# A change to a kernel

A Trainium2 kernel in Tile. Each change is traced through the code before it is run; then its result is given, and at the end why.

## The inputs

From the reference program:

~~~python
D_MODEL = 1024
BATCH = 1
SEQ = 1024
DEPTH = 1
DEC_BATCH = 8
DEC_SEQ = 1
PAST_LEN = 8192
PAGE_SIZE = 128
N_MEM = 256
RWKV_HEAD = 64
RWKV_HEADS = D_MODEL // RWKV_HEAD
RWKV_WIDTH = RWKV_HEADS * RWKV_HEAD
DECAY_LORA = 64
AAA_LORA = 64
GATE_LORA = 128
RWKV_PROJ = 3 * RWKV_WIDTH + DECAY_LORA + AAA_LORA + GATE_LORA
GN_EPS = 64e-5
LRU_WIDTH = D_MODEL
LRU_BLOCKS = 16
LRU_BLOCK = LRU_WIDTH // LRU_BLOCKS
CONV_WIDTH = 4
LRU_C = 8.0
N_BRANCH = 2
PROJ_WIDTH = RWKV_PROJ + 2 * LRU_WIDTH + N_BRANCH * D_MODEL
XA_HEADS = 4
XA_HEAD = D_MODEL // XA_HEADS
D_FF = 2816
DN_ALPHA = (2.0 * DEPTH) ** 0.25
DN_BETA = (8.0 * DEPTH) ** -0.25
LN_EPS = 1e-5
kernel_name = "hybrid_rwkv7_rglru_gated_decoder_step"
F32 = jnp.float32
~~~

The reference program's inputs, by name, type and shape:

~~~text
x_prompt: float32 [1, 1024, 1024]
x_sample: float32 [8, 1, 1024]
mem_prompt: float32 [1, 256, 1024]
cache_mem_k: float32 [1, 8, 256, 4, 256]
cache_mem_v: float32 [1, 8, 256, 4, 256]
state_rwkv: float32 [1, 8, 16, 64, 64]
state_rwkv_shift: float32 [1, 8, 3328]
state_lru: float32 [1, 8, 1024]
state_conv: float32 [1, 8, 3, 1024]
ln_g: float32 [1, 4, 1024]
ln_b: float32 [1, 4, 1024]
ffn1_wi: float32 [1, 1024, 5632]
ffn1_wo: float32 [1, 2816, 1024]
ffn2_wi: float32 [1, 1024, 5632]
ffn2_wo: float32 [1, 2816, 1024]
w_in: float32 [1, 1024, 7424]
shift_mu: float32 [1, 3328]
decay_w0: float32 [1, 1024]
decay_w2: float32 [1, 64, 1024]
aaa_a0: float32 [1, 1024]
aaa_a2: float32 [1, 64, 1024]
gate_g2: float32 [1, 128, 1024]
k_k: float32 [1, 1024]
k_a: float32 [1, 1024]
r_k: float32 [1, 16, 64]
gn_g: float32 [1, 1024]
gn_b: float32 [1, 1024]
conv_w: float32 [1, 4, 1024]
conv_b: float32 [1, 1024]
lru_wr: float32 [1, 16, 64, 64]
lru_br: float32 [1, 1024]
lru_wi: float32 [1, 16, 64, 64]
lru_bi: float32 [1, 1024]
lru_lambda: float32 [1, 1024]
w_mix_out: float32 [1, 1024, 1024]
xa_wq: float32 [1, 1024, 1024]
xa_wk: float32 [1, 1024, 1024]
xa_wv: float32 [1, 1024, 1024]
xa_wo: float32 [1, 1024, 1024]
~~~

## The kernel

This version passes the check below. Parts that the changes do not touch are left out, as marked.

~~~python
import itertools
import math
from contextlib import ExitStack
from types import SimpleNamespace
import concourse.bass as bass
import concourse.tile as tile
from concourse import mybir
from concourse._compat import with_exitstack
F32 = mybir.dt.float32
F32R = mybir.dt.float32r
AF = mybir.ActivationFunctionType
ALU = mybir.AluOpType
PSUM = bass.MemoryType.PSUM
D = 1024
NP = 1024
NS = 8
NT = NP + NS
DFF = 2816
KT = D // 128
# ... lines 20 to 24 left out
CH3 = [(0, 344), (344, 344), (688, 344)]
# ... lines 26 to 63 left out
def more_weights(S, ctx, raw=3, hl=3):
    for seq, nm, n, x in (("rawseq", "wraw", 1, raw), ("hlseq", "whl", 3, hl)):
        xp = ctx.enter_context(S.tc.tile_pool(name="x" + nm, bufs=x))
        S.hlx = xp
        setattr(S, seq, itertools.cycle([xp] * x + [getattr(S, nm)] * n))
def raw_tile(S):
    return next(S.rawseq).tile([128, 2 * HN], F32, tag="raw", name="raw")
def split_half(S, src, nm="w", hp=None, view=lambda t: t, to=None):
    nc = S.nc
    raw = raw_tile(S)[:, :512]
    S.wdma.dma_start(out=view(raw), in_=src)
    if to is None:
        hp = hp or next(S.hlseq)
        to = [hp.tile([128, 512], F32R, tag=nm + x, name=nm + x) for x in "hl"]
    hi, lo = to
    nc.scalar.activation(out=hi, in_=raw, func=AF.Identity)
    nc.vector.tensor_tensor(out=lo, in0=raw, in1=hi.bitcast(F32), op=ALU.subtract)
    return hi, lo
def load_split(S, src, nm="w", hp=None):
    return [split_half(S, src[:, 512 * i:512 * i + 512], nm, hp) for i in range(2)]
def ahead(S, src):
    S.rawseq = itertools.cycle([S.wraw])
    S.ahead = load_split(S, src, hp=S.whl)
# ... lines 87 to 91 left out
    wh, wl = w
    nc.tensor.matmul(ps, wh, xh, start=first, stop=False)
    nc.tensor.matmul(ps, wh, xl, start=False, stop=False)
    nc.tensor.matmul(ps, wl, xh, start=False, stop=last)
def gemm_tile(S, ps, w, xh, xl, c0, n, kt=KT):
# ... lines 97 to 110 left out
def ln_finish(S, st, li, c0, n, final=None, keep=None):
    S.pend.append((c0, c0 + n))
    return ln_stream(S, st, li, c0, n, final, keep)
def ln_stream(S, st, li, c0, n, final, keep):
# ... lines 115 to 129 left out
    for k in range(KT):
        d = acc[:, k, c0:c0 + n]
        nc.vector.tensor_tensor(out=d, in0=d, in1=mu[:, :n], op=ALU.subtract)
        sq.append(S.lnp.tile([128, 344], F32, tag="lnq", name="lnq", bufs=3))
# ... lines 134 to 175 left out
class UpForms:
    def __init__(self, S, ctx):
        self.S = S
        pool = ctx.enter_context(S.tc.tile_pool(name="ft", bufs=1))
        self.T = {i: [pool.tile([128, 4, 2 * HN], F32R, name="T%d%s" % (i, x)) for x in "hl"] for i in (2, 3, 4)}
        self.tmp = ctx.enter_context(S.tc.tile_pool(name="ftt", bufs=2))
    def build(self):
        S = self.S
        nc, acc = S.nc, S.acc
        sub = lambda o, a, b, by=nc.vector: by.tensor_tensor(out=o, in0=a, in1=b, op=ALU.subtract)
        for p in range(2):
            yield from settled(S, 2 * HN * p, 2 * HN)
            N1, N2 = (slice(2 * HN * p + HN * i, 2 * HN * p + HN * i + HN) for i in range(2))
            N = slice(HN * p, HN * p + HN)
            to = lambda i, k: [t[:, k, N] for t in self.T[i]]
# ... lines 191 to 204 left out
        S = self.S
# ... lines 206 to 213 left out
        c0 = 2 * HN * p + HN * c
        return [t[:, r + k, c0:c0 + HN] for t in (self.S.HH, self.S.HL)]
def ffn(S, octx, wi, wo, li, src, pre=(), final=None, keep=None, after=None):
    nc, tc = S.nc, S.tc
    HID = S.dram.tile([JT, 128, NT], F32, name="HID%d" % li)
    with ExitStack() as ctx:
# ... lines 220 to 226 left out
        X = UpForms(S, uctx)
        tmp = pool(uctx, "ftmp", 2)
# ... lines 229 to 255 left out
        def left(j):
# ... lines 257 to 264 left out
            def parts(x):
                hp = next(S.hlseq)
                to = [hp.tile([128, 512], F32R, tag="w" + y, name="w" + y) for y in "hl"]
# ... lines 268 to 323 left out
        hd, wt = {}, {}
        S.hlseq = itertools.cycle([S.whl] * 2 + [S.hlx] * 2)
        def loads(js, to=None):
            for j in js:
                hd[j] = to() if to else (S.HH[:, j % KT, :], S.HL[:, j % KT, :])
                for p in range(2):
                    N = slice(2 * HN * p, 2 * HN * p + 2 * HN)
# ... lines 331 to 336 left out
        S.norms = Norms(S, octx)
        hlast = pool(ctx, "fhl", 3)
        xw = pool(ctx, "fwo", 5)
        S.hlseq = itertools.cycle([S.hlx] * 2 + [xw] * 2 + [S.whl] * 3 + [xw] * 3 + [S.hlx] * 2)
# ... lines 341 to 353 left out
        def down_last(js, ni, st):
            for m in range(KT):
                down_tile(js, m, ni, st)
                yield
        banks = itertools.cycle([ps])
        last = lambda: [hlast.tile([128, NT], F32R, tag="h" + x, name="h" + x) for x in "hl"]
        for g, js in enumerate(groups[:-1]):
            loads(groups[g + 1], last if g + 2 == len(groups) else None)
            for m in range(KT):
                for ni in range(3):
                    down_tile(js, m, ni)
            if 2 <= g < 6:
                for k in (2 * g - 4, 2 * g - 3):
                    for p in range(2):
                        a = S.acc[:, k, 2 * HN * p:2 * HN * p + 2 * HN]
                        x = raw_tile(S)
                        nc.sync.dma_start(out=x, in_=src[k, :, 2 * HN * p:2 * HN * p + 2 * HN])
# ... lines 371 to 374 left out
        for ni in range(3):
            st = SimpleNamespace()
            weave((down_last(groups[-1], ni, st), KT), *pre)
            pre = [(ln_finish(S, st, li, *CH3[ni], final, keep), LN_STEPS)]
    return pre
def setup(ctx, tc, I):
    nc = tc.nc
    S = SimpleNamespace(tc=tc, nc=nc, pend=[])
    S.const = ctx.enter_context(tc.tile_pool(name="const", bufs=1))
    S.hp = ctx.enter_context(tc.tile_pool(name="hp", bufs=1))
    S.wraw = ctx.enter_context(tc.tile_pool(name="wraw", bufs=1))
    S.whl = ctx.enter_context(tc.tile_pool(name="whl", bufs=3))
    S.wdma = nc.sync
    S.dram = ctx.enter_context(tc.tile_pool(name="dram", bufs=1, space=bass.MemoryType.DRAM))
    S.ones_d = S.const.tile([128, 128], F32, name="ones_d")
    nc.vector.memset(S.ones_d, 1.0 / D)
    S.lng = S.const.tile([128, 4, KT], F32, name="lng")
    S.lnb = S.const.tile([128, 4, KT], F32, name="lnb")
    nc.sync.dma_start(out=S.lng, in_=I["ln_g"])
    nc.sync.dma_start(out=S.lnb, in_=I["ln_b"])
    S.mhalf = S.const.tile([128, 8], F32, name="mhalf")
    nc.vector.memset(S.mhalf, -0.5)
    S.ident = S.const.tile([128, 128], F32, name="ident")
    nc.sync.dma_start(out=S.ident, in_=I["cst"][:, 0:128])
    S.HH = S.hp.tile([128, KT, NT], F32R, name="HH")
    S.HL = S.hp.tile([128, KT, NT], F32R, name="HL")
    return S
def load_x(S, xT, c0, n):
    nc = S.nc
    S.pend.append((c0, c0 + n))
    def stream():
        for k in range(KT):
# ... lines 407 to 409 left out
            nc.vector.tensor_tensor(out=S.HL[:, k, c0:c0 + n], in0=a, in1=S.HH[:, k, c0:c0 + n].bitcast(F32),
                                    op=ALU.subtract)
# ... lines 412 to 414 left out
class Norms:
    def __init__(self, S, ctx):
        self.ctx = ctx.enter_context(ExitStack())
        pool = lambda name, **k: self.ctx.enter_context(S.tc.tile_pool(name=name, side="right", **k))
        S.acc = pool("acc", bufs=1).tile([128, KT, NT], F32, name="acc")
        S.lnp = pool("lnp", bufs=1)
        ps = pool("lnps", bufs=2, space=PSUM)
        S.lnps = lambda: ps.tile([128, 512], F32, tag="ln", name="ln")
    def close(self):
# ... lines 424 to 432 stand in the diff
    STT = lambda o, a, s, b, op0, op1: nc.vector.scalar_tensor_tensor(out=o, in0=a, scalar=s, in1=b, op0=op0,
                                                                    op1=op1)
    TSC = lambda o, a, s1, s2, op0, op1: nc.vector.tensor_scalar(out=o, in0=a, scalar1=s1, scalar2=s2, op0=op0,
                                                               **({"op1": op1} if op1 is not None else {}))
    ACT = lambda o, a, f=AF.Identity, **kw: nc.scalar.activation(out=o, in_=a, func=f, **kw)
    half = (slice(0, 64), slice(64, 128))
    with ExitStack() as ctx:
        cp = ctx.enter_context(tc.tile_pool(name="mc", bufs=1))
        dr = ctx.enter_context(tc.tile_pool(name="mdr", bufs=2, space=DRAM))
# ... lines 442 to 444 left out
        psg = lambda n: pst("g", n, 2)
        psi = lambda n: pst("m", n, 1)
        psm = lambda n: pst("m", n, 1)
        pss = lambda n: pst("sc", n, 2)
# ... lines 449 to 454 left out
        for i, t in enumerate((mask, ones1, ones64)):
# ... lines 456 to 459 left out
        V = {nm: vec[:, i, :] for i, nm in enumerate(
            ("w0", "a0", "kk", "ka", "rk", "gng", "gnb", "cb", "br", "bi", "lam", "cw0", "cw1", "cw2", "cw3"))}
# ... lines 462 to 466 left out
        TSC(oka, V["ka"], -0.5, 1.0, ALU.mult, ALU.add)
        hv = {}
        for nm in ("w0", "a0", "ka", "br", "bi"):
            hv[nm] = cp.tile([128, 8], F32, name="h" + nm)
            TSC(hv[nm], V[nm], 0.5, None, ALU.mult, None)
# ... lines 472 to 474 left out
        ACT(sa, V["lam"], AF.Abs)
# ... lines 476 to 478 left out
        TTo(sa, sa, sb, ALU.mult)
        TTo(sb, sa, sa, ALU.mult)
        nc.vector.memset(sd, 1.0 / 17)
        for q in (15, 13, 11, 9, 7, 5, 3, 1):
            TTo(sd, sd, sb, ALU.mult)
            TSC(sd, sd, 1.0 / q, None, ALU.add, None)
        STT(sa, sa, 2.0, sd, ALU.mult, ALU.mult)
        TSC(sb, V["lam"], -1.0, 0.0, ALU.mult, ALU.max)
        TTo(sa, sa, sb, ALU.add)
        TSC(sp8, sa, 4.0, None, ALU.mult, None)
        TSC(nsp8, sa, -4.0, None, ALU.mult, None)
        shs = cp.tile([128, 26, 8], F32, name="shs")
        nc.sync.dma_start(out=shs, in_=I["shift"])
        lst = cp.tile([128, 8, 8], F32, name="lst")
        nc.sync.dma_start(out=lst, in_=I["lru"])
        cst = cp.tile([128, 8, 3, 8], F32, name="cst")
        nc.sync.dma_start(out=cst, in_=I["conv"])
        TTs = [cp.tile([128, 8, 64], F32, name="TT%d" % i) for i in range(2)]
# ... lines 497 to 513 stand in the diff
        def tiles(p):
            return ((p, GR, AF.Identity, 1.0), (8 + p, GK, AF.Identity, 1.0), (16 + p, GV, AF.Identity, 1.0),
                    (26 + p, GL, AF.Identity, 1.0), (34 + p, GE, AF.Gelu_apprx_tanh, 1.0), (50 + p, G1, AF.Tanh, 0.5),
                    (42 + p, G0, AF.Tanh, 0.5))
        def ends(p, early):
            for i in range(3 if early else 0):
                nc.sync.dma_start(out=O["shift"][:, 8 * i + p, :], in_=GD[p][:, i, NP - 1:NT])
            if not early:
# ... lines 522 to 539 stand in the diff
            ep_ = c2.enter_context(tc.tile_pool(name="lorae", bufs=2))
            lps = c2.enter_context(tc.tile_pool(name="lorap", bufs=6, space=PSUM))
            psl = lambda n: lps.tile([128, 512], F32, tag="g", name="g")[:, :n]
            R = [lp.tile([128, 1 + NT], F32, name="LR%d" % i) for i in range(2)]
            X = [lp.tile([128, NT], F32, name="LX%d" % i) for i in range(2)]
            L = [[lp.tile([128, NT], F32R, name="L%s%d" % (x, i)) for x in "HL"] for i in range(2)]
            def low_in(i, w, cs):
                for c0, n in cs:
                    q = psl(n)
                    yield from cols(w, c0, n, q)
                    ACT(R[i][:, 1 + c0:1 + c0 + n], q)
                    ACT(X[i][:, c0:c0 + n], q, scale=omu[:, 24 + i:25 + i])
            def first():
                w = [S.ahead] + [load_split(S, I["w_in"][mt]) for mt in (25, *(x[0] for x in tiles(0)[:2]))]
                for cs in ([c] for c in CH3):
                    for i in range(2):
                        yield from low_in(i, w[i], cs)
                    for i in range(2):
                        yield from project(0, *tiles(0)[i], w[2 + i], cs, psl, lp)
            def low_out():
                for i in range(2):
                    r, x, (xh, xl) = R[i], X[i], L[i]
                    m1 = mu[:, 24 + i:25 + i]
                    nc.vector.memset(r[:, 0:1], 0.0)
                    STT(x[:, 0:NP], r[:, 0:NP], m1, x[:, 0:NP], ALU.mult, ALU.add)
                    STT(x[:, NP:NT], shs[:, 24 + i, :], m1, x[:, NP:NT], ALU.mult, ALU.add)
                    nc.sync.dma_start(out=O["shift"][:, 24 + i, :], in_=r[:, NP:NT + 1])
# ... lines 567 to 571 left out
                    TTo(xl, x, xh.bitcast(F32), ALU.subtract)
                    yield
                    yield
                for p in range(S.npairs):
# ... lines 576 to 580 left out
                    TTo(ll, lw, lh.bitcast(F32), ALU.subtract)
                    for c0, n in CH3:
                        t = ep_.tile([128, 3, 344], F32, tag="t", name="t")[:, :, :n]
                        for i, (P_, x) in enumerate(((half[0], 0), (half[1], 0), (slice(0, 128), 1))):
# ... lines 585 to 593 left out
                        nc.sync.dma_start(out=GD[p][:, GZ:GA + 1, c0:c0 + n], in_=t[:, 0:2])
                        nc.sync.dma_start(out=GD[p][:, GG, c0:c0 + n], in_=t[:, 2])
                        yield
            def rest():
                for p, i in ((0, 2), (1, 0), (1, 1), (1, 2)):
                    x = tiles(p)[i]
                    yield from project(p, *x, load_split(S, I["w_in"][x[0]]), CH3, psl, lp)
                    if i == 2:
                        ends(p, True)
                ready.update((p, i) for p in range(2) for i in range(3))
# ... lines 604 to 616 stand in the diff
        def inv_norm(sq, ob, c, op, q, r, tag, wait=2):
            q = q.rearrange("p (t h) -> p t h", h=2)
            for t in range(2):
                nc.tensor.matmul(q[:, t, :], sq[:, 128 * t:128 * t + 128], ob, start=True, stop=True)
            v = tmp(tag, 4, 2)
            TSC(v, q.rearrange("p t h -> p (t h)"), c, None, op, None)
            nc.gpsimd.tensor_tensor(out=v, in0=v, in1=mhalf[:, 0:4], op=ALU.pow)
            ACT(sq.rearrange("p (g c) -> p g c", c=64), v.unsqueeze(2).to_broadcast([128, 4, 64]))
            for _ in range(wait):
# ... lines 626 to 631 left out
        def stage(U, i):
            p, n, P, st = U.p0 + i, U.n, Ps[U.p0 + i], U.st
            col = lambda t: t[:, p:p + 1]
            c0, w = NCW[n]
            assert all((p, j) in ready for j in range(3))
            R = ta.tile([128, 3, 265], F32, tag="R", name="R", bufs=1)
            if n == 0:
                nc.vector.memset(R[:, :, 0:1], 0.0)
                nc.sync.dma_start(out=R[:, :, 1:1 + w], in_=GD[p][:, 0:3, 0:w])
            else:
                nc.sync.dma_start(out=R[:, :, 0:1 + w], in_=GD[p][:, 0:3, c0 - 1:c0 + w])
            za = ta.tile([128, 2, 264], F32, tag="za", name="za", bufs=1)
            nc.sync.dma_start(out=za[:, :, :w], in_=GD[p][:, GZ:GA + 1, c0:c0 + w])
            xs = []
            for j in range(3):
                x = tmp("x%d" % j)[:, :w]
                mt = 8 * j + p
                ACT(x, R[:, j, 1:1 + w], scale=omu[:, mt:mt + 1])
                STT(x[:, 0:256], R[:, j, 0:256], mu[:, mt:mt + 1], x[:, 0:256], ALU.mult, ALU.add)
                if n == 3:
                    STT(x[:, 256:264], shs[:, mt, :], mu[:, mt:mt + 1], x[:, 256:264], ALU.mult, ALU.add)
                xs.append(x)
                yield
            xr, xk, xv = xs
            sg, a = za[:, 0, :w], za[:, 1, :w]
            ku, s2 = tmp("ku")[:, :w], tmp("s2")[:, :w]
            ACT(ku, xk, scale=col(V["kk"]))
            ACT(s2, ku, AF.Square)
            yield
            rs = yield from inv_norm(s2[:, 0:256], ob1, 1e-24, ALU.max, psm(4), lambda: psm(256), "ivs")
            ept = tmp("ep")
            va = ept[:, :w]
            if n == 3:
                P.sv = t1.tile([128, 6, 8], F32, tag="sv", name="sv", bufs=4)
                P.sg = t1.tile([128, 3, 8], F32, tag="sg", name="sg", bufs=4)
                nc.vector.tensor_copy(out=P.sv[:, 3, :], in_=ku[:, 256:264])
                nc.vector.tensor_copy(out=P.sv[:, 4, :], in_=a[:, 256:264])
            TTo(ku[:, 0:256], ku[:, 0:256], rs, ALU.mult)
            ACT(va, a, scale=col(hv["ka"]), bias=col(oka))
            TTo(xk, xk, va, ALU.mult)
            STT(a[:, 0:256], a[:, 0:256], 1.0, ku[:, 0:256], ALU.add, ALU.mult)
            yield
            STT(s2, xk, col(V["rk"]), xr, ALU.mult, ALU.mult)
# ... lines 675 to 685 stand in the diff
            nc.vector.tensor_tensor_scan(out=cs, data0=rst, data1=sg[:, 0:256], initial=0.0, op0=ALU.mult,
                                         op1=ALU.add)
            cs3 = c3(cs)
            nc.vector.tensor_copy(out=ref[:, 4 * n:4 * n + 4], in_=cs3[:, :, 31])
            TTo(cs3, cs3, ref[:, 4 * n:4 * n + 4].unsqueeze(2).to_broadcast([128, 4, 64]), ALU.subtract)
            nc.vector.tensor_copy(out=dend[:, 4 * n:4 * n + 4], in_=cs3[:, :, 63])
            if n == 3:
                for j, t in ((0, xr), (2, xk), (5, xv)):
                    nc.vector.tensor_copy(out=P.sv[:, j, :], in_=t[:, 256:264])
                ACT(P.sv[:, 1, :], sg[:, 256:264], AF.Exp, scale=-C0)
            yield
            sgm = sg[:, 0:256]
            TTo(sgm, cs, sgm, ALU.subtract)
            ACT(ep, cs, AF.Exp, scale=-C0)
            ACT(cs, cs, AF.Exp, scale=C0)
# ... lines 701 to 703 left out
            BN = ta.tile([128, 4, 3, 64], F32, tag="BN", name="BN")
            STT(AR[:, :, 0, :], c3(ku), -1.0, c3(sgm), ALU.mult, ALU.mult)
            TTo(AR[:, :, 1, :], c3(xr), c3(ep), ALU.mult)
            STT(BN[:, :, 0, :], c3(a), 0.5, c3(cs), ALU.mult, ALU.mult)
            TTo(BN[:, :, 1, :], c3(xk), c3(cs), ALU.mult)
            yield
            nc.gpsimd.tensor_copy(out=BN[64:128, :, 2, :], in_=BN[64:128, :, 0, :])
            SC, BK, QZ = [], [], U.QZ[:, i]
            bn = lambda h, c: BN[half[h], c, h:h + 2, :].rearrange("p x s -> p (x s)")
            q = [pss(512).rearrange("p (c t) -> p c t", t=128) for _ in range(2)]
            for c in range(4):
                for h in range(2):
                    nc.tensor.matmul(q[h][:, c, :], bn(h, c), AR[half[h], c, :, :].rearrange("p x s -> p (x s)"),
                                     start=True, stop=True)
            for h in range(2):
                sc = st.tile([128, 4, 128], F32, tag="SC%d" % h, name="SC%d" % h)
                TTo(sc, q[h], mask.unsqueeze(1).to_broadcast([128, 4, 128]), ALU.mult)
                for b in range(2):
                    r0 = 64 * h + 32 * b
                    nc.sync.dma_start(out=U.D1[b, h, 4 * i:4 * i + 4].rearrange("c s t -> s c t"),
                                      in_=sc[r0:r0 + 32, :, 32 * b:32 * b + 32])
                ACT(U.L21[64 * h:64 * h + 32, 4 * i:4 * i + 4, :], sc[64 * h:64 * h + 32, :, 32:64])
                SC.append(sc)
                yield
            q = [pss(256).rearrange("p (c t) -> p c t", t=64) for _ in range(2)]
            for c in range(4):
                for h in range(2):
                    nc.tensor.transpose(q[h][:, c, :], bn(h, c), ident[half[h], half[h]])
            for h in range(2):
                bk = st.tile([128, 4, 64], F32, tag="BK%d" % h, name="BK%d" % h)
                ACT(bk, q[h])
                BK.append(bk)
# ... lines 736 to 739 left out
            for c2 in range(2):
                for h in range(2):
                    ACT(QZ[half[1 - h], c2::2, h, :], q[half[c2], :, 64 * h:64 * h + 64])
            if n == 0:
                for h in range(2):
                    nc.vector.memset(QZ[half[h], 0, h, :], 0.0)
            U.AR.append(AR)
            U.SC.append(SC)
            U.BK.append(BK)
        def inverse(U):
            TT = U.TT
            iv = ta.tile([128, 32, 32], F32, tag="iv", name="iv")
# ... lines 752 to 754 left out
            tq = ta.tile([128, 8, 32], F32, tag="tq", name="tq")
            pr = ta.tile([128, 256], F32, tag="pr", name="pr")
            nc.sync.dma_start(out=tq, in_=I["cst"][:, 768:1024].rearrange("p (a b) -> p a b", b=32))
            for i in range(1, 32):
# ... lines 759 to 761 left out
                nc.vector.tensor_reduce(out=tq[:, 0:m, i], in_=pv, axis=mybir.AxisListType.X, op=ALU.add)
# ... lines 763 to 768 left out
            TB = ta.tile([128, 4, 32], F32, tag="TB", name="TB")
            for h in range(2):
                for b in range(2):
                    r0 = 64 * h + 32 * b
                    nc.sync.dma_start(out=TT[r0:r0 + 32, :, 32 * b:32 * b + 32], in_=D2[b, h].rearrange("c s i -> s c i"))
                    nc.sync.dma_start(out=TB[r0:r0 + 32], in_=D2[1, h, b::2].rearrange("c s i -> s c i"))
            for _ in range(17):
                yield
            TN = ta.tile([128, 8, 32], F32, tag="TN", name="TN")
            M1 = ta.tile([128, 256], F32, tag="pr", name="M1").rearrange("p (c s) -> p c s", s=64)
            q = psi(256).rearrange("p (c s) -> p c s", s=64)
            for h in range(2):
                B0 = slice(64 * h, 64 * h + 32)
                nc.vector.transpose(out=TN[B0], in_=TT[B0, :, 0:32])
                for c in range(0, 8, 2):
                    nc.tensor.matmul(q[half[h], c // 2, :], U.L21[B0, c:c + 2, :].rearrange("p c t -> p (c t)"),
                                     TN[B0, c:c + 2, :].rearrange("p c s -> p (c s)"), start=True, stop=True)
            yield
            TTo(M1, q, S.bd32.unsqueeze(1).to_broadcast([128, 4, 64]), ALU.mult)
            q = psi(128).rearrange("p (c s) -> p c s", s=32)
            for h in range(2):
                for c in range(4):
                    nc.tensor.matmul(q[half[h], c, :], M1[half[h], c, :], TB[half[h], c, :], start=True, stop=True)
            for h in range(2):
                for b in range(2):
                    r0 = 64 * h + 32 * b
                    ACT(TT[64 * h:64 * h + 32, b::2, 32:64], q[r0:r0 + 32])
            yield
            for i in range(2):
                for h in range(2):
                    ACT(U.SC[i][h][half[h], :, 0:64], U.AR[i][half[h], :, 0, :])
        def branch(p, n, P):
            col = lambda t: t[:, p:p + 1]
            c0, w = NCW[n]
            while (p, G1) not in ready:
                yield
            if n == 0:
                P.wg = ta.tile([128, 2, 128], F32, tag="wg", name="wg", bufs=2)
                nc.sync.dma_start(out=P.wg, in_=I["lruw"][p])
            wg = P.wg
            cb = tmp("cb", 267)
            if n == 0:
                nc.vector.memset(cb[:, 0:3], 0.0)
                nc.sync.dma_start(out=cb[:, 3:3 + w], in_=GD[p][:, GL, 0:w])
            else:
                nc.sync.dma_start(out=cb[:, 0:3 + w], in_=GD[p][:, GL, c0 - 3:c0 + w])
            ge = ta.tile([128, 2, 264], F32, tag="ge", name="ge")[:, :, :w]
            nc.sync.dma_start(out=ge, in_=GD[p][:, GE:G1 + 1, c0:c0 + w])
            xc = tmp("xc")[:, :w]
            ACT(xc, cb[:, 3:3 + w], scale=col(V["cw3"]), bias=col(V["cb"]))
            for j in range(3):
                STT(xc[:, 0:256], cb[:, j:j + 256], col(V["cw%d" % j]), xc[:, 0:256], ALU.mult, ALU.add)
                if n == 3:
                    STT(xc[:, 256:264], cst[:, p, j, :], col(V["cw%d" % j]), xc[:, 256:264], ALU.mult, ALU.add)
            yield
            gr, gi, th = tmp("gr")[:, :w], tmp("gi")[:, :w], tmp("cb", 267)[:, :w]
            for i, (g, b) in enumerate(((gr, "br"), (gi, "bi"))):
                q = psm(w)
                nc.tensor.matmul(q, wg[:, i, :], xc, start=True, stop=True)
                ACT(g, q, AF.Tanh, scale=0.5, bias=col(hv[b]))
                yield
            ACT(th, gr, AF.Tanh, scale=col(sp8), bias=col(sp8))
            ACT(gr, gr, AF.Exp, scale=col(nsp8), bias=col(nsp8))
            yield
            STT(gi, gi, 1.0, xc, ALU.add, ALU.mult)
            ACT(xc, gr, AF.Square)
            STT(th, xc, 1.0, th, ALU.add, ALU.mult)
# ... lines 836 to 844 stand in the diff
            P.hl = tmp("hl", 9, 4)
            if n == 3:
                TTo(hs[:, 256:264], gr[:, 256:264], lst[:, p, :], ALU.mult)
                TTo(hs[:, 256:264], hs[:, 256:264], gi[:, 256:264], ALU.add)
                nc.vector.tensor_copy(out=P.hl, in_=hs[:, 255:264])
                nc.sync.dma_start(out=O["lru"][:, p, :], in_=P.hl)
            else:
                nc.vector.tensor_copy(out=P.hl[:, 0:1], in_=hs[:, 255:256])
                P.hl = P.hl[:, 0:1]
# ... lines 854 to 860 stand in the diff
            ACT(S.HH[:, k, c0:c0 + n], e)
            TTo(S.HL[:, k, c0:c0 + n], e, S.HH[:, k, c0:c0 + n].bitcast(F32), ALU.subtract)
# ... lines 863 to 872 stand in the diff
            nc.tensor.matmul(Y, ones64, ysb, start=True, stop=True)
            TTo(ysb, ysb, Y, ALU.subtract)
            ACT(sq, ysb, AF.Square)
            yield
# ... lines 877 to 890 stand in the diff
            else:
                assert "h" in ready
                direct(p, 256 * n, 256, ysb)
        def chain(U, V):
            n = U.n
            TT = U.TT
            scl = tmp("scl", 8, 2).rearrange("p (i c) -> p i c", c=4)
            TTo(scl, U.dend[:, :, 4 * n:4 * n + 4], U.ref[:, :, 4 * n + 1:4 * n + 5], ALU.add)
            ACT(scl, scl, AF.Exp, scale=-C0)
            Y = pst("y", 512, 2)
            Yc = Y.rearrange("p (i c t) -> p i c t", c=4, t=64)
            both = list(itertools.product(range(2), range(2)))
            for c in range(4):
                QZ, SC, BK, AR = U.QZ, U.SC, U.BK, U.AR
                ch = psc(384).rearrange("p (x i t) -> p x i t", i=2, t=64)
                pw, pu, pz = (ch[:, x] for x in range(3))
                for i, h in both:
                    nc.tensor.matmul(pw[half[h], i], SC[i][h][:, c, 0:64], QZ[:, i, c, h, :], start=i == 0, stop=i == 1)
                wsb = tmp("wsb", 128, 2).rearrange("p (i t) -> p i t", t=64)
                nc.vector.tensor_copy(out=wsb, in_=pw)
                yield
                for i, h in both:
                    nc.tensor.matmul(pu[half[h], i], TT[half[h], 4 * i + c, :], wsb[half[h], i], start=i == 0, stop=i == 1)
                for i, h in both:
                    nc.tensor.matmul(Yc[half[h], i, c, :], QZ[half[h], i, c, h, :], AR[i][half[h], c, 1, :], start=i == 0,
                                     stop=False)
                for i, h in both:
                    nc.tensor.matmul(pz[half[h], i], ident[half[h], half[h]], QZ[half[h], i, c, h, :], start=i == 0,
                                     stop=False)
                nc.vector.tensor_copy(out=QZ[half[0], :, c, 0, :], in_=pu[half[0]])
                ACT(QZ[half[1], :, c, 1, :], pu[half[1]])
                yield
                for i, h in both:
                    nc.tensor.matmul(pz[half[h], i], BK[i][h][:, c, :], QZ[:, i, c, h, :], start=False, stop=i == 1)
                for i, h in both:
                    nc.tensor.matmul(Yc[half[h], i, c, :], QZ[:, i, c, h, :], SC[i][h][:, c, 64:128], start=False,
                                     stop=i == 1)
                if n == 3 and c == 3:
                    sf = tmp("sf", 128).rearrange("p (i t) -> p i t", t=64)
                    dst = [sf[half[h]] for h in range(2)]
                elif c == 3:
                    dst = [V.QZ[half[h], :, 0, h, :] for h in range(2)]
                else:
                    dst = [QZ[half[h], :, c + 1, h, :] for h in range(2)]
                for h in range(2):
                    TTo(dst[h], pz[half[h]], scl[half[h], :, c:c + 1].to_broadcast([64, 2, 64]), ALU.mult)
                if c < 3:
                    yield
            if n == 3:
                for i in range(2):
                    nc.sync.dma_start(out=O["prwkv"][U.p0 + i], in_=sf[:, i])
            yield itertools.chain(*(post(U.p0 + i, n, Y[:, 256 * i:256 * i + 256]) for i in range(2))), 14
        def samples_a(p, P):
            sv, sg = P.sv, P.sg
            nc.sync.dma_start(out=sg[:, 1, :], in_=GD[p][:, GG, NP:NT])
            v = tmp("v8", 8, 4, t1)
            ACT(v, sv[:, 3, :], AF.Square)
# ... lines 948 to 953 left out
            TTo(sv[:, 3, :], sv[:, 3, :], v, ALU.mult)
            STT(sv[:, 4, :], sv[:, 4, :], 1.0, sv[:, 3, :], ALU.add, ALU.mult)
            q = psm(128)[0:40]
            nc.tensor.transpose(q, sv[:, 0:5, :].rearrange("p j b -> p (j b)"), ident)
            s = tmp("gsq", 256)[0:40, 0:128]
            ACT(s, q)
            P.T3 = dr.tile([40, 128], F32, tag="T3", name="T3")
            nc.sync.dma_start(out=P.T3, in_=s)
        def samples_b(p, P):
            y, T3 = tmp("y8", 8, 4, t1), P.T3
            P.y8 = y
            sv = P.sv
# ... lines 966 to 1000 stand in the diff
            e0 = tmp("e0", 8, 4, t1)
            nc.sync.dma_start(out=e0, in_=GD[p][:, G0, NP:NT])
            while len(P.lm) < 4:
                yield
            v = tmp("w8", 8, 4, t1)
            q = psm(8)
            nc.tensor.matmul(q, ones64, y, start=True, stop=True)
            TTo(y, y, q, ALU.subtract)
            ACT(v, y, AF.Square)
# ... lines 1010 to 1013 left out
            nc.gpsimd.tensor_tensor(out=v, in0=v, in1=mhalf, op=ALU.pow)
            STT(sg[:, 1, :], e0, 1.0, sg[:, 1, :], ALU.add, ALU.mult)
            yield
            yield
            STT(y, y, col(V["gng"]), v, ALU.mult, ALU.mult)
            STT(y, y, col(V["gnb"]), sg[:, 0, :], ALU.add, ALU.add)
            STT(y, y, 0.5, sg[:, 1, :], ALU.mult, ALU.mult)
            STT(y, sg[:, 2, :], 0.5, y, ALU.mult, ALU.add)
            if p < S.npairs - 2:
                nc.sync.dma_start(out=MG[p, :, NP:NT], in_=y)
# ... lines 1024 to 1033 stand in the diff
                                      256 * j < c0 + n):
                            yield
                        e = tmp("ev", 344, 2)[:, :n]
                        nc.sync.dma_start(out=e, in_=MG[k, :, c0:c0 + n])
# ... lines 1038 to 1044 stand in the diff
        def out_last(n, w, st_, tags=(("g", 2),)):
            c0, n = NCW[n]
            tags = itertools.cycle(tags)
            nc.sync.dma_start(out=S.acc[:, :, c0:c0 + n], in_=HD[:, :, c0:c0 + n].rearrange("m p c -> p m c"))
            for m in range(KT):
                tag, bufs = next(tags)
                q = pst(tag, n, bufs)
                for i in range(2):
                    k = KT - 2 + i
                    mm3(nc, q, wblock(w[i], m), S.HH[:, k, c0:c0 + n], S.HL[:, k, c0:c0 + n], i == 0, i == 1)
# ... lines 1055 to 1058 left out
                STT(a, q, 1.0 / ALPHA, a, ALU.mult, ALU.add)
                ln_stat_step(S, st_, m, c0, n)
                yield
        S.bd32 = cp.tile([128, 64], F32, name="bd32")
        nc.sync.dma_start(out=S.bd32, in_=I["cst"][:, 1024:1088])
        Ps = []
        units = []
        def stage_unit(t):
            g, n = divmod(t, 4)
            U = SimpleNamespace(p0=2 * g, n=n, TT=TTs[t % 2], AR=[], SC=[], BK=[])
            if n == 0:
# ... lines 1070 to 1076 stand in the diff
            U.QZ = U.st.tile([128, 2, 4, 2, 64], F32, tag="QZ", name="QZ", bufs=bufs)
            U.L21 = ta.tile([128, 8, 32], F32, tag="L21", name="L21", bufs=2)
            U.D1 = dr.tile([2, 2, 8, 32, 32], F32, tag="D1", name="D1")
            units.append(U)
            for i in range(2):
                yield from stage(U, i)
            for i in range(2 if n == 3 else 0):
                yield from samples_a(U.p0 + i, Ps[U.p0 + i])
        def branches(ts):
            for t in ts:
                for i in range(2):
                    p = 2 * (t // 4) + i
                    yield from branch(p, t % 4, Ps[p])
        def part(g, n):
            yield from itertools.islice(g, n)
        def pairs_of(f, g):
# ... lines 1093 to 1099 stand in the diff
        for t in range(nu):
            g, n = divmod(t, 4)
            s = [(chain(units[t - 1], units[t]), 13)] if t else []
            s.append((inverse(units[t]), 52))
            if t + 1 < nu:
                s.append((stage_unit(t + 1), 40 if n == 2 else 34))
            to = nu if t == nu - 1 else t
            if to > nbr:
# ... lines 1108 to 1121 stand in the diff
                         view=lambda t: t.rearrange("p (m c) -> p m c", c=128)) for i in range(2)]
             for k in (KT - 2, KT - 1)]
        sts = [SimpleNamespace() for _ in NCW]
        norm = lambda n: (ln_finish(S, sts[n], 1, *NCW[n]), LN_STEPS)
        def early():
            for n in range(2):
                yield from out_last(n, w, sts[n])
                yield norm(n)
        kps = ctx.enter_context(tc.tile_pool(name="kps", bufs=1, space=PSUM))
        mem = memory_kv(S, ctx, I, O, lambda n: kps.tile([128, 512], F32, tag="kv", name="kv")[:, :n])
        weave((chain(units[-1], None), 45), (early(), 43), (part(mem, 35), 20))
# ... lines 1133 to 1138 left out
def memory_kv(S, ctx, I, O, psg):
    nc, tc = S.nc, S.tc
    S.KD = S.dram.tile([8, 128, 256], F32, name="KD")
    S.VD = S.dram.tile([2, 128, 1024], F32, name="VD")
    pool = ctx.enter_context(tc.tile_pool(name="kp", bufs=2))
    mp = ctx.enter_context(tc.tile_pool(name="kmp", bufs=1))
    mh, ml = (mp.tile([128, KT, 256], F32R, name=nm) for nm in ("memh", "meml"))
    for k in range(KT):
        t = pool.tile([128, 256], F32, tag="mi", name="mi")
        nc.sync.dma_start(out=t, in_=I["memT"][128 * k:128 * k + 128, :])
        nc.scalar.activation(out=mh[:, k], in_=t, func=AF.Identity)
        nc.vector.tensor_tensor(out=ml[:, k], in0=t, in1=mh[:, k].bitcast(F32), op=ALU.subtract)
        if k % 2:
            yield
    for m in range(8):
        w = load_split(S, I["wk"][m])
        q = psg(256)
        for k in range(KT):
            mm3(nc, q, wblock(w, k), mh[:, k], ml[:, k], k == 0, k == KT - 1)
            if k == 3:
                yield
        t = pool.tile([128, 256], F32, tag="mi", name="mo")
# ... lines 1161 to 1164 left out
    for c in range(4):
        q = psg(512).rearrange("p (t c) -> p t c", c=256)
        for kp in range(4):
            wh, wl = split_half(S, I["wv"][4 * c + kp])
            for k, t in itertools.product(range(2), range(2)):
                T, C = slice(128 * t, 128 * t + 128), slice(256 * k, 256 * k + 256)
                k = 2 * kp + k
                mm3(nc, q[:, t], (mh[:, k, T], ml[:, k, T]), wh[:, C], wl[:, C], k == 0 and t == 0, k == KT - 1 and t == 1)
            yield
        for i in range(2):
            t = pool.tile([128, 256], F32, tag="mi", name="vo")
            nc.scalar.activation(out=t, in_=q[:, i], func=AF.Identity)
            for to in (S.VD, O["mv"]):
                nc.sync.dma_start(out=to[i, :, 256 * c:256 * c + 256], in_=t)
        yield
def attention(S, I, li, pre, after, keep):
    nc, tc = S.nc, S.tc
    SCL = 1.0 / 16.0
    with ExitStack() as ctx:
        ps = ctx.enter_context(tc.tile_pool(name="aps", bufs=1, space=PSUM))
        more_weights(S, ctx, 1, 5)
        op = ctx.enter_context(tc.tile_pool(name="ao", bufs=5))
        qp = ctx.enter_context(tc.tile_pool(name="aq", bufs=4))
        dr = ctx.enter_context(tc.tile_pool(name="adr", bufs=2, space=bass.MemoryType.DRAM))
        kv = ctx.enter_context(tc.tile_pool(name="akv", bufs=2))
        t1 = ctx.enter_context(tc.tile_pool(name="at", bufs=1))
# ... lines 1191 to 1193 left out
        def split(h, l, src):
            nc.scalar.activation(out=h, in_=src, func=AF.Identity)
# ... lines 1196 to 1199 left out
        def softmax(s, np_, tag):
# ... lines 1201 to 1204 left out
            sm = t1.tile([128, 1], F32, tag="sm" + tag, name="sm", bufs=4)[0:np_]
# ... lines 1206 to 1233 left out
        def attend(h):
            (kh, vh), (kl, vl) = ((t[:, 0], t[:, 1]) for t in KV[h])
            for n in range(4):
                qh, ql = Q[h][n]
                ph, pl = (t1.tile([128, 2, 256], F32R, tag=x, name=x) for x in ("ph", "pl"))
                ps_ = []
                for t in range(2):
                    T = slice(128 * t, 128 * t + 128)
# ... lines 1242 to 1247 left out
                for t in range(2):
                    T = slice(128 * t, 128 * t + 128)
# ... lines 1250 to 1297 left out
        def down(hs, n, w, st=None, tags=(("g", 2),)):
# ... lines 1299 to 1352 left out
    S = setup(ctx, tc, I)
# ... lines 1354 to 1356 left out
    S.npairs = 8
    nc.sync.dma_start(out=O["conv2"], in_=I["conv"][:, :, 1:3, :])
    S.norms = Norms(S, ctx)
# ... lines 1360 to 1378 left out
    I = {}
# ... lines 1380 to 1384 left out
    I["w_in"] = mtiles(inp["w_in"][0])
    I["w_mix"] = mtiles(inp["w_mix_out"][0])
# ... lines 1387 to 1424 left out
def _unlayout(o):
# ... lines 1426 to 1436 left out
    sc = np.concatenate([c2, cv[3:][:, None]], 1)[None]
# ... lines 1438 to 1447 left out
    I = {k[3:-5]: nc.dram_tensor(k, v.shape, _mybir.dt.from_np(v.dtype), kind="ExternalInput").ap()
         for k, v in arrays.items()}
# ... lines 1450 to 1455 left out
~~~

## The check

Each version is built for the chip and then run in the instruction-level simulator with its race detector on. The run must end, and the outputs must be finite and agree with the reference within bounds. A version can fail by a data race, a semaphore race, a deadlock, NaN or inf, wrong values, a read of memory that it has not written, or a refusal by the build. The simulator fills memory that was never written with NaN and refuses most reads of bytes that still belong to an earlier tile. Tile gives a tile its slot at its first write; tiles of one tag take their slots in the order in which the code first writes them, while other ready work may be reordered; a deadlock over slots is found when the kernel is built.

## Change 1, to the kernel above

~~~diff
--- before.py
+++ after.py
@@ -424,9 +424,9 @@
         self.ctx.close()
 NCW = [(0, 256), (256, 256), (512, 256), (768, 264)]
 DRAM = bass.MemoryType.DRAM
-GR, GK, GV, GZ, GA, GL, GE, G1, G0, GG = range(10)
+GR, GK, GV, GZ, GA, GL, GE, G1, G0, GG, GB, GM = range(12)
 FILL = [42] * 11 + [37] * 5
-LATE = ("ev", "ref", "dend", "scl", "sm", "wsb", "sf", "ysb", "gsq", "ivc", "bv", "lm")
+LATE = ("ev", "ref", "dend", "scl", "sm", "wsb", "sf", "ysb", "gsq", "ivc", "lm")
 def mixer(octx, S, I, O, MG, HD, pre):
     nc, tc = S.nc, S.tc
     TTo = lambda o, a, b, op: nc.vector.tensor_tensor(out=o, in0=a, in1=b, op=op)
@@ -497,17 +497,19 @@
         for t in TTs:
             nc.gpsimd.memset(t, 0.0)
         FD = S.dram.tile([8, 128, NT], F32, name="FD")
-        GD = [S.dram.tile([128, 10, NT], F32, name="GD%d" % p) for p in range(8)]
+        GD = [S.dram.tile([128, 12, NT], F32, name="GD%d" % p) for p in range(8)]
         def cols(w, c0, n, q, kt=KT):
             yield from settled(S, c0, n)
             for k in range(kt):
                 mm3(nc, q, wblock(w, k), S.HH[:, k, c0:c0 + n], S.HL[:, k, c0:c0 + n], k == 0, k == kt - 1)
                 if k % 2:
                     yield
-        def project(p, mt, gi, func, sc, w, cs, psg, pool):
+        def project(p, mt, gi, func, sc, w, cs, psg, pool, then=None):
             for c0, n in cs:
                 q = psg(n)
                 yield from cols(w, c0, n, q)
+                if then and c0 < CH3[2][0]:
+                    then()
                 e = pool.tile([128, 344], F32, tag="ev", name="ev", bufs=2)[:, :n]
                 ACT(e, q, func, scale=sc)
                 nc.sync.dma_start(out=GD[p][:, gi, c0:c0 + n], in_=e)
@@ -522,18 +524,26 @@
                 nc.sync.dma_start(out=O["conv"][:, p, :], in_=GD[p][:, GL, NP - 3:NT])
         ready = set()
         def gemms():
+            todo = []
             for g in range(S.npairs // 2):
-                ps_ = (2 * g, 2 * g + 1)
-                for xs, early in (((0, 1, 2), True), ((3, 4, 5), False), ((6,), False)):
-                    if g or not early:
-                        for p in ps_:
-                            for x in (tiles(p)[i] for i in xs):
-                                yield from project(p, *x, load_split(S, I["w_in"][x[0]]), CH3, psg, t1)
-                                ready.add((p, x[1]))
-                            if 6 not in xs:
-                                ends(p, early)
+                for xs in ((0, 1, 2), (3, 4, 5), (6,)):
+                    if g or xs[0]:
+                        todo += [(p, tiles(p)[i], i) for p in (2 * g, 2 * g + 1) for i in xs]
+            src = [I["w_in"][x[0]] for _, x, _ in todo] + [I["w_mix"][m] for m in range(KT)]
+            W = [[] for _ in src]
+            queue = itertools.chain(((W[j], x[:, 512 * i:512 * i + 512]) for j, x in enumerate(src) for i in range(2)))
+            def load():
+                for to, x in itertools.islice(queue, 1):
+                    to.append(split_half(S, x))
+            load()
+            load()
+            for j, (p, x, i) in enumerate(todo):
+                yield from project(p, *x, W[j], CH3, psg, t1, load)
+                ready.add((p, x[1]))
+                if i in (2, 5):
+                    ends(p, i == 2)
             ready.add("h")
-            yield from out_proj()
+            yield from out_proj(W[len(todo):], load)
         with ExitStack() as c2:
             more_weights(S, c2, 3, 6)
             lp = c2.enter_context(tc.tile_pool(name="lora", bufs=1))
@@ -604,13 +614,14 @@
             weave((first(), 31), *pre)
             weave((low_out(), 29), (rest(), 49))
         S.norms.close()
-        S.rawseq, S.hlseq = itertools.cycle([S.wraw]), itertools.cycle([S.whl])
         pools.update(dict.fromkeys(("g", "ch", "y"), ctx.enter_context(tc.tile_pool(name="mps", bufs=1, space=PSUM))))
         st0 = ctx.enter_context(tc.tile_pool(name="mst", bufs=2))
         t1 = ctx.enter_context(tc.tile_pool(name="mt", bufs=1))
         actx = ctx.enter_context(ExitStack())
         stages = itertools.cycle([(st0, 1)] + [(actx.enter_context(tc.tile_pool(name="msa", bufs=4)), 2)] * 2)
         ta = actx.enter_context(tc.tile_pool(name="ma", bufs=1))
+        S.rawseq = itertools.cycle([S.wraw])
+        S.hlseq = itertools.cycle([S.whl] * 3 + [actx.enter_context(tc.tile_pool(name="mwhl", bufs=1))])
         pools.update(dict.fromkeys(("i", "m", "sc"), actx.enter_context(tc.tile_pool(name="mpa", bufs=1, space=PSUM))))
         def tmp(tag, n=264, bufs=1, pool=None):
             return (pool or (t1 if tag in LATE else ta)).tile([128, n], F32, tag=tag, name=tag, bufs=bufs)
@@ -675,11 +686,11 @@
             yield
             pb = psm(w)
             nc.tensor.matmul(pb, ones1, s2, start=True, stop=True)
-            bv = tmp("bv", 256, 8)
+            bv = tmp("bv", 256, 2)
             TTo(bv, xv[:, 0:256], pb[:, 0:256], ALU.mult)
+            nc.sync.dma_start(out=GD[p][:, GB, c0:c0 + 256], in_=bv)
             if n == 3:
                 TTo(P.sg[:, 0, :], xv[:, 256:264], pb[:, 256:264], ALU.mult)
-            P.bv.append(bv)
             yield
             cs, ep = tmp("cs")[:, :256], ept[:, :256]
             ref, dend = U.ref[:, i], U.dend[:, i]
@@ -836,9 +847,7 @@
             ACT(th, th, AF.Sqrt)
             yield
             STT(gi, gi, 0.5, th, ALU.mult, ALU.mult)
-            S.lm_live += 1
-            assert S.lm_live <= 4
-            hs = tmp("lm", 264, 4)
+            hs = tmp("lm", 264, 2)
             nc.vector.tensor_tensor_scan(out=hs[:, 0:256], data0=gr[:, 0:256], data1=gi[:, 0:256],
                                          initial=0.0 if n == 0 else P.hl, op0=ALU.mult, op1=ALU.add)
             yield
@@ -854,7 +863,8 @@
             hs = hs[:, :w]
             TTo(hs, hs, ge[:, 0], ALU.mult)
             STT(hs, ge[:, 1], 1.0, hs, ALU.add, ALU.mult)
-            P.lm.append(hs)
+            nc.sync.dma_start(out=GD[p][:, GM, c0:c0 + 256], in_=hs[:, 0:256])
+            P.lm.append(n)
             if n == 3:
                 nc.vector.tensor_copy(out=P.sg[:, 2, :], in_=hs[:, 256:264])
         def direct(k, c0, n, e):
@@ -863,10 +873,10 @@
         def post(p, n, Y):
             col = lambda t: t[:, p:p + 1]
             c0, P = NCW[n][0], Ps[p]
-            while (p, G0) not in ready:
-                yield
-            tg = t1.tile([128, 2, 256], F32, tag="tg", name="tg")
-            nc.sync.dma_start(out=tg, in_=GD[p][:, G0:GG + 1, c0:c0 + 256])
+            while (p, G0) not in ready or n not in P.lm:
+                yield
+            tg = t1.tile([128, 4, 256], F32, tag="tg", name="tg")
+            nc.sync.dma_start(out=tg, in_=GD[p][:, G0:GM + 1, c0:c0 + 256])
             ysb, sq = tmp("ysb", 256, 1), tmp("gsq", 256)
             ACT(ysb, Y)
             yield
@@ -877,14 +887,11 @@
             rs = yield from inv_norm(sq, ob64, GN_EPS, ALU.add, Y[:, 0:4], lambda: Y, "ivc", 1)
             STT(ysb, ysb, col(V["gng"]), rs, ALU.mult, ALU.mult)
             yield
-            STT(ysb, ysb, col(V["gnb"]), P.bv[n][:, 0:256], ALU.add, ALU.add)
+            STT(ysb, ysb, col(V["gnb"]), tg[:, 2], ALU.add, ALU.add)
             STT(tg[:, 0], tg[:, 0], 1.0, tg[:, 1], ALU.add, ALU.mult)
             yield
-            while len(P.lm) <= n:
-                yield
             STT(ysb, ysb, 0.5, tg[:, 0], ALU.mult, ALU.mult)
-            STT(ysb, P.lm[n][:, 0:256], 0.5, ysb, ALU.mult, ALU.add)
-            S.lm_live -= 1
+            STT(ysb, tg[:, 3], 0.5, ysb, ALU.mult, ALU.add)
             if p < S.npairs - 2:
                 nc.sync.dma_start(out=MG[p, :, 256 * n:256 * n + 256], in_=ysb)
                 ready.add(("mg", p, n))
@@ -966,35 +973,37 @@
             b8 = lambda t: t.unsqueeze(2).to_broadcast([128, 4, 64])
             for b0 in (0, 4):
                 B = slice(b0, b0 + 4)
-                s_, t_ = (ta.tile([128, 4, 64], F32, tag=x, name=x) for x in ("ws", "wt"))
+                s_ = ta.tile([128, 4, 64], F32, tag="ws", name="ws")
                 nc.sync.dma_start(out=s_, in_=I["srwkv"][p].rearrange("p (b k) -> p b k", k=64)[:, B])
                 def row(j):
+                    t = ta.tile([128, 4, 64], F32, tag="wt", name="wt", bufs=2)
                     for h in range(2):
-                        nc.sync.dma_start(out=t_[half[h]], in_=T3[8 * j + b0:8 * j + b0 + 4, 64 * h:64 * h + 64].unsqueeze(
+                        nc.sync.dma_start(out=t[half[h]], in_=T3[8 * j + b0:8 * j + b0 + 4, 64 * h:64 * h + 64].unsqueeze(
                             0).to_broadcast([64, 4, 64]))
-                    return t_
+                    return t
                 yb = y[:, B]
-                row(3)
-                yield
-                TTo(t_, s_, t_, ALU.mult)
-                nc.vector.tensor_reduce(out=yb, in_=t_, axis=mybir.AxisListType.X, op=ALU.add)
+                r3 = row(3)
+                r1 = row(1)
+                yield
+                yield
+                TTo(r3, s_, r3, ALU.mult)
+                nc.vector.tensor_reduce(out=yb, in_=r3, axis=mybir.AxisListType.X, op=ALU.add)
+                r4 = row(4)
                 TSC(yb, yb, 0.5, None, ALU.mult, None)
-                row(1)
-                yield
-                TTo(s_, s_, t_, ALU.mult)
-                row(4)
-                yield
-                TTo(t_, t_, b8(yb), ALU.mult)
-                TTo(s_, s_, t_, ALU.subtract)
-                row(2)
-                yield
-                TTo(t_, t_, b8(sv[:, 5, B]), ALU.mult)
-                TTo(s_, s_, t_, ALU.add)
+                TTo(s_, s_, r1, ALU.mult)
+                r2 = row(2)
+                yield
+                yield
+                TTo(r4, r4, b8(yb), ALU.mult)
+                TTo(s_, s_, r4, ALU.subtract)
+                r0 = row(0)
+                TTo(r2, r2, b8(sv[:, 5, B]), ALU.mult)
+                TTo(s_, s_, r2, ALU.add)
                 nc.sync.dma_start(out=O["srwkv"][p].rearrange("p (b k) -> p b k", k=64)[:, B], in_=s_)
-                row(0)
-                yield
-                TTo(t_, s_, t_, ALU.mult)
-                nc.vector.tensor_reduce(out=yb, in_=t_, axis=mybir.AxisListType.X, op=ALU.add)
+                yield
+                yield
+                TTo(r0, s_, r0, ALU.mult)
+                nc.vector.tensor_reduce(out=yb, in_=r0, axis=mybir.AxisListType.X, op=ALU.add)
         def samples_c(p, P):
             col = lambda t: t[:, p:p + 1]
             y, sg = P.y8, P.sg
@@ -1024,10 +1033,9 @@
                 ready.add(("mg", p, 4))
             else:
                 direct(p, NP, NS, y)
-        def out_proj():
+        def out_proj(W, load):
             kt = KT - 2
             for m in range(KT):
-                w_ = load_split(S, I["w_mix"][m])
                 for c0, n in CH3:
                     for k in range(kt) if m == 0 else ():
                         while not all(("mg", k, j) in ready for j in range(5) if c0 < (NT if j == 4 else 256 * j + 256) and
@@ -1038,7 +1046,9 @@
                         direct(k, c0, n, e)
                         yield
                     q = psg(n)
-                    yield from cols(w_, c0, n, q, kt)
+                    yield from cols(W[m], c0, n, q, kt)
+                    if c0 < CH3[2][0]:
+                        load()
                     e = tmp("ev", 344, 2)[:, :n]
                     ACT(e, q, scale=1.0 / ALPHA)
                     nc.sync.dma_start(out=FD[m, :, c0:c0 + n], in_=e)
@@ -1070,7 +1080,7 @@
                 U.ref = tmp("ref", 34, 2).rearrange("p (i c) -> p i c", i=2)
                 U.dend = tmp("dend", 32, 2).rearrange("p (i c) -> p i c", i=2)
                 nc.vector.memset(U.ref[:, :, 16:17], 0.0)
-                Ps.extend(SimpleNamespace(bv=[], lm=[]) for _ in range(2))
+                Ps.extend(SimpleNamespace(lm=[]) for _ in range(2))
             else:
                 U.ref, U.dend = units[-1].ref, units[-1].dend
             U.st, bufs = next(stages)
@@ -1093,7 +1103,7 @@
             for i in range(2):
                 yield from f(2 * g + i, Ps[2 * g + i])
         nu = 2 * S.npairs
-        nbr = S.lm_live = 0
+        nbr = 0
         late_steps = []
         fill = gemms()
         rounds(13, [(stage_unit(0), 34), (part(fill, 42), 42)], late_steps, True)
@@ -1108,14 +1118,17 @@
                 s.append((branches(range(nbr, to)), 12 * (to - nbr)))
                 nbr = to
             if n == 3:
-                s.append((pairs_of(samples_b, g), 21))
-            elif n == 1 and g:
+                s.append((samples_b(2 * g, Ps[2 * g]), 13))
+            if (n == 0 and t) or t == nu - 1:
+                s.append((samples_b(2 * ((t - 1) // 4) + 1, Ps[2 * ((t - 1) // 4) + 1]), 13))
+            if n == 1 and g:
                 s.append((pairs_of(samples_c, g - 1), 10))
             s.append((part(fill, FILL[t]) if t < nu - 1 else fill, FILL[t]))
             rounds(13, s, late_steps, t < nu - 1)
         weave(pairs_of(samples_c, S.npairs // 2 - 1))
         actx.close()
         S.norms = Norms(S, octx)
+        more_weights(S, ctx, 2, 1)
         wp = ctx.enter_context(tc.tile_pool(name="wmix", bufs=4))
         fp = ctx.enter_context(tc.tile_pool(name="fmix", bufs=2))
         w = [[split_half(S, I["w_mix"][4 * i:4 * i + 4, :, 128 * k:128 * k + 128].rearrange("m p c -> p m c"), hp=wp,
~~~

### Trace

1. The hunks, in order.
 - Constants: `GB, GM` become indices 10 and 11, and `"bv"` leaves `LATE`.
 - `GD`: planes go from 10 to 12, and `project` gains `then`.
 - `gemms`: a flat `todo` list, with weight halves queued through `load()`.
 - Pools: `hlseq` cycles `whl` three times, then the new pool `mwhl` (bufs=1).
 - `stage`: `bv` has bufs 2 and goes by DMA to plane `GB`.
 - `branch`: `lm` has bufs 2 and goes to plane `GM`; `P.lm` holds chunk numbers.
 - `post`: `tg` has four planes, with a wait for `n in P.lm`.
 - `samples_b`: tag `wt` has bufs 2, `ws` stays at one slot, and rows are fetched ahead.
 - `out_proj`: weights come from `W`.
 - Main loop: `samples_b` is split over rounds; `more_weights(S, ctx, 2, 1)` is added at the end.

2. Planes: are the slices right? `range(12)` gives G0=8, GG=9, GB=10, GM=11. `G0:GM + 1` is 8:12, four planes, matching `tg` `[128, 4, 256]`. `tg[:, 2]` is therefore bv and `tg[:, 3]` is lm, as the arithmetic needs. `GB` is written in `stage`, which precedes `chain` of that unit. `GM` is written just before `P.lm.append(n)`, and `post` tests `n not in P.lm` before its read is issued. Those DRAM tiles are tracked, so the read follows the write.

3. `lm` with two slots: can an old reader linger? After `branch`, `hs` is read only by the DMA to `GM` and, for n = 3, by the copy into `P.sg[:, 2, :]`. The carry lives in `P.hl`, a separate tile. The tile is finished inside its own branch call, and branches run one after another within `branches`. Two slots suffice. The same holds for `bv`: one multiply writes it and one DMA reads it.

4. Weight prefetch: is `W[j]` full before `project` uses it? Two `load()` calls precede the loop, filling `W[0]`. During each project, `c0 < CH3[2][0]` (688) holds for c0 = 0 and 344, giving two loads, hence both halves of `W[j+1]`. The last todo entry fills the first `W_mix` pair, and each m in `out_proj` fills the next; at m = 7 `islice` returns nothing. The hi/lo cycle has four places. At the first `then` of project j, the new half takes the place of a `W[j-1]` half, whose last matmul is earlier in the code. No slot wait runs backwards there.

5. Order in `todo`: for g = 0, `if g or xs[0]` drops (0, 1, 2), which `first` and `rest` already did. For later g the order is xs, then p, then i, as before. `ends` fires at i = 2 and i = 5. This matches the removed loops.

6. Space during the main loop, per partition: bv loses 6 KiB and lm about 2 KiB. `tg` gains 2, `wt` 1, and `mwhl` 4 (two 2 KiB tiles). The net is about 1 KiB less. `mwhl` lies in `actx`, and `hlseq` is replaced by `more_weights` after `actx.close()`. The total at that later point cannot be formed, because the sizes of the other pools are not all printed.

7. One `samples_b` alone: does `wt` with two slots close? First writes run r3, r1, r4, r2, r0. r4 needs r3 released, and `reduce(... in_=r3 ...)` comes before `row(4)`. r2 needs r1 released, and `TTo(s_, s_, r1, ALU.mult)` comes before `row(2)`. r0 follows the last use of r4. The next b0 takes the slots of r2 and then r0 after their last uses. A single generator is sound.

8. Are two generators ever live together? With npairs = 8, nu = 16. At t = 3 the call is `samples_b(0)`; at t = 4, `samples_b(1)`; at t = 7, p = 2; at t = 8, p = 3; at t = 11 and 12, p = 4 and 5. At t = 15, n = 3 appends `samples_b(6)`, and `t == nu - 1` also appends `samples_b(2 * (14 // 4) + 1)` = `samples_b(7)`. Both are separate entries of the same `s` passed to `rounds(13, s, ...)`. The removed form was `pairs_of(samples_b, g)`, which ran p completely before p + 1. That sequencing is gone for this pair.

9. Interleaving at t = 15. The body of `rounds` is left out, but entries carry step counts (chain 13, inverse 52) against 13 rounds, which reads as a share of each generator per round. `samples_b` has six yields per b0, twelve in all, so 13 steps means one per round. Call p = 6 A and p = 7 B. A's first step writes wsA and requests r3A and r1A. B's first step writes wsB and requests r3B and r1B. Both come before A's third step, which requests r4A.

10. Slots. `ws` is `ta.tile(..., tag="ws")` without `bufs`, in `ma` with bufs=1, so there is one slot. wsB must wait for wsA's last access, `TTo(r0, s_, r0, ALU.mult)` of A's first b0. That needs r0A, and before it `TTo(r4, r4, b8(yb), ...)` with r4A. The `wt` first writes are in code order: r3A, r1A, r3B, r1B, r4A. When A has used r3A and r1A, their two slots go to r3B and r1B. r3B is released only after `TTo(r3, s_, r3, ALU.mult)` of B, and r1B after `TTo(s_, s_, r1, ALU.mult)`; both read wsB. So r4A waits for r3B, r3B for wsB, wsB for wsA's release, and wsA for r4A. The cycle is closed.

11. Could reordering break it? r4A passing r3B would violate the order of first writes within tag `wt`. If r3B instead waits behind wsB, r4A waits behind r3B all the same. The two tiles are also first written by DMAs on `nc.sync`, so no other engine frees them. A `rounds` that finishes A before starting B would escape, but the step counts contradict that.

12. Remaining: T3 in `dr`: pair g's T3 is read until t = 4g + 4, and the next pair's is written in round 4g + 6. `y8` and `sv` have four slots, and `samples_c(g - 1)` at n = 1 follows `samples_b` of n = 0. These hold.

13. Weighing: data paths, indices and prefetch hold up. The pairing of `samples_b(6)` and `samples_b(7)` at t = 15 over one `ws` slot and two `wt` slots makes a circular slot wait, independent of timing. The forecast is a deadlock found while building. The remaining doubt is the unprinted `rounds`.

Verdict before the run: it deadlocks (chance of passing: 10 in 100).

### Result

The version deadlocked.

~~~text
DeadlockException: Deadlock detected!
Tile ws_24355 (needed by I-24356, InstDMACopy from kernel.py::977) is waiting for a slot of tag 'ws' (without tag= or offset=, a tile's tag is its name) of pool 'ma' (bufs=1); all of that tag's slots are held by ws_24346.
Tile wt_24463 (needed by I-24464, InstDMACopy from kernel.py::981) is waiting for a slot of tag 'wt' (without tag= or offset=, a tile's tag is its name) of pool 'ma' (bufs=2); all of that tag's slots are held by wt_24357, wt_24360.
Tile g_25374 (needed by I-25375, InstMatmult from kernel.py::93) is waiting for a slot of tag 'g' (without tag= or offset=, a tile's tag is its name) of pool 'mps' (bufs=2); all of that tag's slots are held by g_25308, g_25351.
Tile f_25381 (needed by I-25382, InstDMACopy from kernel.py::1067) is waiting for a slot of tag 'f' (without tag= or offset=, a tile's tag is its name) of pool 'fmix' (bufs=2); all of that tag's slots are held by f_25315, f_25358.
Tile mi_25386 (needed by I-25387, InstDMACopy from kernel.py::1161) is waiting for a slot of tag 'mi' (without tag= or offset=, a tile's tag is its name) of pool 'kp' (bufs=2); all of that tag's slots are held by mi_25329, mi_25333.
Tile raw_25861 (needed by I-25862, InstDMACopy from kernel.py::74) is waiting for a slot of tag 'raw' (without tag= or offset=, a tile's tag is its name) of pool 'wraw' (bufs=1); all of that tag's slots are held by raw_25781.
Tile raw_25933 (needed by I-25934, InstDMACopy from kernel.py::74) is waiting for a slot of tag 'raw' (without tag= or offset=, a tile's tag is its name) of pool 'xwraw' (bufs=2); all of that tag's slots are held by raw_25787, raw_25855.
Tile wh_25783 (needed by I-25785, InstActivation from kernel.py::79) is waiting for a slot of tag 'wh' (without tag= or offset=, a tile's tag is its name) of pool 'xwhl' (bufs=1); all of that tag's slots are held by wh_25541.
[cut]
~~~

## Trying a fix

Step 10 found it: `ws_24355` is wsB, held off by wsA `ws_24346`; `wt_24463` is r4A, behind r3B and r1B (`wt_24357`, `wt_24360`). Round 15 must run `samples_b(7)` after `samples_b(6)`, as `pairs_of` does. The message is cut.

~~~diff
--- before.py
+++ after.py
@@ -1118,7 +1118,9 @@
                 s.append((branches(range(nbr, to)), 12 * (to - nbr)))
                 nbr = to
-            if n == 3:
+            if t == nu - 1:
+                s.append((pairs_of(samples_b, g), 25))
+            elif n == 3:
                 s.append((samples_b(2 * g, Ps[2 * g]), 13))
-            if (n == 0 and t) or t == nu - 1:
+            if n == 0 and t:
                 s.append((samples_b(2 * ((t - 1) // 4) + 1, Ps[2 * ((t - 1) // 4) + 1]), 13))
             if n == 1 and g:
~~~

With one `samples_b` at a time, each `ws` and `wt` slot is last used before its next tile is written in the code. The pair has 24 yields, hence the count 25; earlier rounds keep their split. No space is added. The other waits in the message likely follow from the first two. The remaining risk is a fault in the last round or in the later weave that the deadlock hid, or pacing in the unprinted `rounds`. Chance of passing: 85 in 100.

The patched version passed the check.

The pass confirms that running `samples_b(6)` before `samples_b(7)` cures the deadlock in the check; the patched version was not run on a chip. "Round 15 must run" is too strong: a second `ws` slot would also break the cycle, if it fits. Only the overlap of these two in round 15 is given up; the earlier split and the rest of the change stay. No hunk was tested alone. The reading of `rounds` and of the later waits is a guess at left-out lines.

## Why change 1 failed

Tiles of one tag take their slots at their first writes, in code order, and a slot comes free only after the last use of its tile. The slot counts come from the code, and the rule of first writes from the check's description.

Before the change, `pairs_of(samples_b, g)` ended one generator before the next began, so the single `ws` slot was enough in each round.

On a chip. The build stops while the instructions are being ordered, so no program exists and nothing reaches a chip.

The trace in hindsight. Steps 8 to 10 decided it: they name the pair, the round and the cycle. Step 11 has one false remark: "so no other engine frees them". The DMAs on `nc.sync` make the first writes, but VectorE's reads, `TTo` and `tensor_reduce`, end the tiles' use. The conclusion does not rest on it.

Step 9 rested on the left-out body of `rounds`; the deadlock, and its absence once the two run in sequence, bear out that the generators interleave. The patched version leaves the prefetch, `GB`/`GM` and the two-slot `lm` and `bv` as they are, and the run passed with them; it tested none of them alone.

To carry over. When a change lets two generators that share small tags run interleaved instead of in sequence, evaluate the schedule condition for every round, the last included. For any round where two are live, follow the first writes of each tag across both generators against the slot counts.
